# A change to a kernel

A Trainium2 kernel in Tile for eight cores. Each change is traced through the code before it is run; then its result is given, and at the end why.

## The inputs

From the reference program:

~~~python
D_MODEL = 1024
BATCH = 1
SEQ = 1024
DEPTH = 1
CHUNK = 64
N_META = 16
N_HEADS = 8
HEAD_DIM = 64
V_HEAD_DIM = 2 * HEAD_DIM
ATT_QK = N_HEADS * 2 * HEAD_DIM
ATT_V = N_HEADS * V_HEAD_DIM
CONV_CH = D_MODEL
CONV_K = 31
D_FF = 2816
FFN_CONV_K = 3
QB = 128
NEG_INF = -1e30
IN_COLS = 2 * ATT_QK + ATT_V + 2 * CONV_CH + 2 * D_MODEL
kernel_name = "hybrid_diffattn_conformer_conv_stream_block"
_drawn_inputs = setup_float32
def setup_float32(seed: int = 0) -> dict:
    key = jax.random.key(0)
    ks = jax.random.split(key, 24)
    f32 = jnp.float32
    nrm = lambda k, shape, scale: (jax.random.normal(k, shape, f32) * scale)
    gain = lambda k, shape: 1.0 + 0.05 * jax.random.normal(k, shape, f32)
    L = DEPTH
    return {
        "x": nrm(ks[0], (BATCH, SEQ, D_MODEL), 1.0),
        "meta_tokens": nrm(ks[1], (N_META, D_MODEL), 0.5),
        "norm_mix_w": gain(ks[2], (L, D_MODEL)),
        "w_in": nrm(ks[3], (L, D_MODEL, IN_COLS), D_MODEL ** -0.5),
        "lambda_q1": nrm(ks[4], (L, HEAD_DIM), 0.1),
        "lambda_k1": nrm(ks[5], (L, HEAD_DIM), 0.1),
        "lambda_q2": nrm(ks[6], (L, HEAD_DIM), 0.1),
        "lambda_k2": nrm(ks[7], (L, HEAD_DIM), 0.1),
        "subln_w": gain(ks[8], (L, V_HEAD_DIM)),
        "conv_dw_w": nrm(ks[9], (L, CONV_K, CONV_CH), CONV_K ** -0.5),
        "conv_dw_b": nrm(ks[10], (L, CONV_CH), 0.02),
        "conv_ln_w": gain(ks[11], (L, CONV_CH)),
        "conv_ln_b": nrm(ks[12], (L, CONV_CH), 0.02),
        "w_conv_out": nrm(ks[13], (L, CONV_CH, D_MODEL), CONV_CH ** -0.5),
        "w_out": nrm(ks[14], (L, D_MODEL, D_MODEL), D_MODEL ** -0.5),
        "norm_ffn_w": gain(ks[15], (L, D_MODEL)),
        "w_up": nrm(ks[16], (L, D_MODEL, 2 * D_FF), D_MODEL ** -0.5),
        "ffn_dw_w": nrm(ks[17], (L, FFN_CONV_K, 2 * D_FF), FFN_CONV_K ** -0.5),
        "ffn_dw_b": nrm(ks[18], (L, 2 * D_FF), 0.02),
        "w_down": nrm(ks[19], (L, D_FF, D_MODEL), D_FF ** -0.5),
        "norm_final_w": gain(ks[20], (D_MODEL,)),
    }
def setup_float32(seed=0):
    import zlib
    import numpy as np
    out = dict(_drawn_inputs(seed))
    spreads = {}
    factors = {'lambda_k1': 4.194,
     'lambda_q2': 4.465,
     'conv_dw_b': 4.839,
     'conv_ln_w': 2.966,
     'conv_ln_b': 8.0,
     'ffn_dw_b': 4.263,
     'subln_w': 3.628,
     'norm_ffn_w': 2.941}
    for name, (base, spread) in spreads.items():
        noise = np.random.default_rng([zlib.crc32(name.encode()), seed]).standard_normal(out[name].shape)
        drawn = base * np.exp(spread * noise) if base else spread * noise
        out[name] = __import__('jax').numpy.asarray(drawn.astype(out[name].dtype))
    for name, factor in factors.items():
        out[name] = (out[name] * factor).astype(out[name].dtype)
    return out
def setup_inputs():
    return {k: jnp.asarray(v).astype(jnp.bfloat16) for k, v in setup_float32(0).items()}
~~~

## The kernel

This version passes the check below.

~~~python
import concourse.bass as bass
import concourse.tile as tile
from concourse import mybir
from concourse.masks import make_identity
BF = mybir.dt.bfloat16
F32 = mybir.dt.float32
ACT = mybir.ActivationFunctionType
ALU = mybir.AluOpType
AX = mybir.AxisListType
GROUPS = [list(range(8))]
NP = 1040
CHUNKS = [(0, 400), (400, 784), (784, 1040)]
SEC = {"q": 0, "k": 1, "v": 2, "ga": 3, "gb": 4, "gatt": 5, "gconv": 6}
def input_shard_spec():
    ax = ("core_a", "core_b", "hbm")
    return {
        "conv_dw_w": (None, None, ax),
        "conv_dw_b": (None, ax),
    }
def kernel(tc, ins, outs):
    nc = tc.nc
    V, S, G, T, SY = nc.vector, nc.scalar, nc.gpsimd, nc.tensor, nc.sync
    x = ins["x"]
    out = outs[0]
    pid = SY.partition_id()
    from contextlib import ExitStack
    with ExitStack() as es:
        arena = es.enter_context(tc.tile_pool(name="arena", bufs=1))
        const = es.enter_context(tc.tile_pool(name="const", bufs=1))
        work = es.enter_context(tc.tile_pool(name="work", bufs=1))
        small = es.enter_context(tc.tile_pool(name="small", bufs=4))
        att_es = ExitStack()
        dram = es.enter_context(tc.tile_pool(name="dram", bufs=1, space=bass.MemoryType.DRAM))
        rot = att_es.enter_context(tc.tile_pool(name="rot", bufs=2))
        att = att_es.enter_context(tc.tile_pool(name="att", bufs=1))
        psum_es = ExitStack()
        pb = psum_es.enter_context(tc.tile_pool(name="pb", bufs=2, space=bass.MemoryType.PSUM))
        pa_ = psum_es.enter_context(tc.tile_pool(name="pa_", bufs=2, space=bass.MemoryType.PSUM))
        po_ = psum_es.enter_context(tc.tile_pool(name="po_", bufs=1, space=bass.MemoryType.PSUM))
        pf_ = psum_es.enter_context(tc.tile_pool(name="pf_", bufs=1, space=bass.MemoryType.PSUM))
        def psa(shape, dt, name):
            return pa_.tile(shape, dt, name=name, tag="a")
        def pso(shape, dt, name):
            return po_.tile(shape, dt, name=name, tag="o")
        def psf(shape, dt, name):
            return pf_.tile(shape, dt, name=name, tag="f")
        w_co = arena.tile([128, 8, 1024], BF, name="w_co", offset=0)
        w_o = arena.tile([128, 8, 1024], BF, name="w_o", offset=16384)
        nT = arena.tile([128, 8, NP], BF, name="nT", offset=90112)
        wi = {}
        for n, s in SEC.items():
            wi[n] = arena.tile([128, 8, 128], BF, name=f"wi_{n}", offset=106752 + 2048 * s)
        XOFF = 32768
        U4OFF = 121088
        ident = const.tile([128, 128], BF, name="ident")
        make_identity(nc, ident[:])
        ones_inv = const.tile([128, 128], BF, name="ones_inv")
        V.memset(ones_inv[:], 1.0 / 1024)
        identf = const.tile([128, 128], F32, name="identf")
        V.tensor_copy(identf[:], ident[:])
        onesf = const.tile([128, 128], F32, name="onesf")
        V.memset(onesf[:], 1.0)
        eps6 = const.tile([128, 1], F32, name="eps6")
        V.memset(eps6[:], 1e-6)
        warm = const.tile([128, 1], F32, name="warm")
        S.activation(warm[:], eps6[:], ACT.Tanh)
        mhalf = const.tile([128, 1], F32, name="mhalf")
        V.memset(mhalf[:], -0.5)
        def rpow(o, i, eps):
            n = o.shape[0]
            G.tensor_single_scalar(o, i, eps, ALU.add)
            G.tensor_tensor(o, o, mhalf[:n], ALU.pow)
        xt = []
        xm = arena.tile([16, 1024], BF, name="xm", offset=49152)
        SY.dma_start(xm[:], ins["meta_tokens"][:, :])
        vec1 = const.tile([128, 128], BF, name="vec1")
        vec2 = const.tile([128, 128], BF, name="vec2")
        V.memset(vec1[:], 0.0)
        V.memset(vec2[:], 0.0)
        def rows(name, n):
            a = ins[name]
            a = a[0] if len(a.shape) == 2 else a
            return a.rearrange("(r c) -> r c", c=128)
        for j in range(8):
            xt.append(arena.tile([128, 1024], BF, name=f"x{j}", offset=XOFF + 2048 * j))
            (S if j % 2 else SY).dma_start(xt[j][:], x[0, 128 * j:128 * (j + 1), :])
            if j == 1:
                S.dma_start(vec1[0:8, :], rows("norm_mix_w", 8))
        def load_wi(n):
            src = ins["w_in"][0].rearrange("(k p) c -> p k c", p=128)
            SY.dma_start(wi[n][:], src[:, :, bass.ds(pid * 128 + SEC[n] * 1024, 128)])
        for n in ["gb", "ga", "k", "q", "v", "gconv", "gatt"]:
            load_wi(n)
        cw = const.tile([8, 4, 128], BF, name="cw")
        V.memset(cw[:], 0.0)
        wsrc = ins["conv_dw_w"][0]
        SY.dma_start(cw[0:7], wsrc[0:28, :].rearrange("(s r) c -> s r c", r=4))
        SY.dma_start(cw[7:8, 0:3], wsrc[28:31, :].rearrange("(s r) c -> s r c", r=3))
        lam4 = const.tile([128, 4, 64], BF, name="lam4")
        for q, n in enumerate(["lambda_q1", "lambda_k1", "lambda_q2", "lambda_k2"]):
            SY.dma_start(lam4[:, q, :], ins[n][0:1, :].to_broadcast([128, 64]))
        SY.dma_start(vec1[8:16, :], rows("conv_ln_w", 8))
        SY.dma_start(vec1[16:24, :], rows("conv_ln_b", 8))
        SY.dma_start(vec1[24:32, :], rows("norm_ffn_w", 8))
        SY.dma_start(vec1[32:76, :], rows("ffn_dw_b", 44))
        SY.dma_start(vec1[76:77, :], ins["conv_dw_b"][:, :])
        SY.dma_start(vec1[77:78, :], ins["subln_w"][:, :])
        SY.dma_start(vec1[80:124, :], ins["ffn_dw_w"][0, 0].rearrange("(r c) -> r c", c=128))
        SY.dma_start(vec2[0:44, :], ins["ffn_dw_w"][0, 1].rearrange("(r c) -> r c", c=128))
        last_vec = SY.dma_start(vec2[44:88, :], ins["ffn_dw_w"][0, 2].rearrange("(r c) -> r c", c=128))
        man = tc.manual_schedule(engines={mybir.EngineType.PE, mybir.EngineType.Activation, mybir.EngineType.DVE, mybir.EngineType.Pool})
        man.__enter__()
        VC1 = const.tile([128, 128], F32, name="VC1")
        VC2 = const.tile([128, 88], F32, name="VC2")
        wmix = const.tile([128, 8], F32, name="wmix")
        upad = arena.tile([128, 1072], BF, name="upad", offset=129664)
        S1 = work.tile([128, 8, 2, 130], BF, name="S1")
        S2 = work.tile([128, 8, 130], BF, name="S2")
        kT = att.tile([128, NP], BF, name="kT")
        qT = att.tile([128, NP], BF, name="qT")
        sa = att.tile([128, NP], BF, name="sa")
        vx = att.tile([128, 9, 128], BF, name="vx")
        V.memset(upad[:, 0:30], 0.0)
        V.memset(upad[:, 1070:1072], 0.0)
        def norm_A(xtile, n):
            sq = rot.tile([128, 1024], BF, name="sqj", tag="at")
            ss = small.tile([128, 1], F32, name="ss")
            S.activation(sq[:n], xtile[:n], ACT.Square, scale=1.0 / 32, accum_out=ss[:n])
            rs = small.tile([128, 1], F32, name="rs")
            rpow(rs[:n], ss[:n], 1e-6)
            return rs
        def norm_B(xtile, n, rs):
            xn = rot.tile([128, 1024], BF, name="xn")
            V.tensor_scalar(xn[:n], xtile[:n], rs[:n], None, ALU.mult)
            pt = pb.tile([128, 8, 128], BF, name="pt", tag="s")
            for k in range(8):
                T.transpose(pt[:, k, :n], xn[:n, 128 * k:128 * (k + 1)], ident[:n, :n])
            return pt
        def norm_C(pt, n, p0):
            V.tensor_copy(nT[:, :, p0:p0 + n], pt[:, :, :n])
        def scale_wi(n, eng):
            eng.tensor_tensor(wi[n][:], wi[n][:], wmix[:].unsqueeze(2).to_broadcast([128, 8, 128]), ALU.mult)
        PS = [psa, psf, psa, pso]
        alt = [0]
        def pbank(name):
            alt[0] += 1
            return PS[alt[0] % 4]([128, 512], F32, name)
        def proj(n, c, mk=pbank):
            t0, t1 = CHUNKS[c]
            p = mk(f"pj_{n}{c}") if mk is pbank else mk([128, 512], F32, f"pj_{n}{c}")
            for k in range(8):
                T.matmul(p[:, 0:t1 - t0], wi[n][:, k, :], nT[:, k, t0:t1], start=(k == 0), stop=(k == 7))
            return p[:, 0:t1 - t0]
        ths = {}
        def do_gb(c):
            t0, t1 = CHUNKS[c]
            th = rot.tile([128, 400], BF, name="thb")
            S.activation(th[:, 0:t1 - t0], proj("gb", c), ACT.Tanh, scale=0.5)
            ths[c] = th
        def do_ga(c):
            t0, t1 = CHUNKS[c]
            V.scalar_tensor_tensor(upad[:, 30 + t0:30 + t1], ths[c][:, 0:t1 - t0], 1.0, proj("ga", c), ALU.add, ALU.mult)
        def do_k(c):
            t0, t1 = CHUNKS[c]
            V.tensor_copy(kT[:, t0:t1], proj("k", c))
        def do_q(c):
            t0, t1 = CHUNKS[c]
            S.activation(qT[:, t0:t1], proj("q", c), ACT.Copy, scale=0.125)
        xtl = [(xt[0], 128, 16), (xm, 16, 0)] + [(xt[j], 128, 16 + 128 * j) for j in range(1, 8)]
        pvm = psf([128, 8], BF, "pvm")
        rss = [norm_A(xtl[0][0], xtl[0][1])]
        T.transpose(pvm[:], vec1[0:8, :], ident[0:8, 0:8])
        V.tensor_copy(wmix[:], pvm[:])
        after = {3: [(do_gb, 0)], 4: [(do_ga, 0)], 6: [(do_gb, 1)], 7: [(do_ga, 1)]}
        rss.append(norm_A(xtl[1][0], xtl[1][1]))
        pts = [norm_B(xtl[0][0], xtl[0][1], rss[0])]
        for a in range(9):
            if a + 2 < 9:
                rss.append(norm_A(xtl[a + 2][0], xtl[a + 2][1]))
            if a + 1 < 9:
                pts.append(norm_B(xtl[a + 1][0], xtl[a + 1][1], rss[a + 1]))
            if a == 2:
                scale_wi("gb", V)
            norm_C(pts[a], xtl[a][1], xtl[a][2])
            if a == 3:
                scale_wi("ga", V)
            for f, c in after.get(a, []):
                f(c)
        for n in ("k", "q", "v", "gatt", "gconv"):
            scale_wi(n, G)
        U4 = arena.tile([128, 4, 1068], BF, name="U4", offset=U4OFF)
        fence = [None]
        def build_u4(rs):
            for g in range(4):
                for r in rs:
                    o, i = U4[32 * r:32 * r + 32, g, :], upad[32 * g:32 * g + 32, r:r + 1068]
                    if r < 2:
                        V.tensor_copy(o, i)
                    else:
                        fence[0] = SY.dma_start(o, i)
        do_k(0)
        do_q(0)
        do_gb(2)
        do_ga(2)
        build_u4([2, 3])
        do_k(1)
        do_q(1)
        last_u4 = fence[0]
        pv1 = psa([128, 128], BF, "pv1")
        T.transpose(pv1[:], vec1[:], ident[:])
        V.tensor_copy(VC1[:], pv1[:])
        pv2 = psf([128, 128], BF, "pv2")
        T.transpose(pv2[:], vec2[:], ident[:])
        V.tensor_copy(VC2[:], pv2[:, 0:88])
        lnh = const.tile([128, 16], F32, name="lnh")
        V.tensor_single_scalar(lnh[:], VC1[:, 8:24], 0.5, ALU.mult)
        subw = const.tile([128, 1], F32, name="subw")
        V.tensor_single_scalar(subw[:], VC1[:, 77:78], 0.8, ALU.mult)
        wffn = VC1[:, 24:32]
        bff = VC1[:, 32:76]
        cb = VC1[:, 76:77]
        fw = [VC1[:, 80:124], VC2[:, 0:44], VC2[:, 44:88]]
        lp = const.tile([128, 2, 64], F32, name="lp")
        V.tensor_tensor(lp[:], lam4[:, 0::2, :], lam4[:, 1::2, :], ALU.mult)
        ls = const.tile([128, 2], F32, name="ls")
        V.tensor_reduce(ls[:], lp[:], AX.X, ALU.add)
        le = const.tile([128, 2], F32, name="le")
        S.activation(le[:], ls[:], ACT.Exp)
        nlam = const.tile([128, 1], F32, name="nlam")
        V.tensor_scalar(nlam[:], le[:, 1:2], le[:, 0:1], -0.2, ALU.subtract, ALU.add)
        cw4 = const.tile([128, 4, 8], F32, name="cw4")
        pc = psf([128, 4, 8], BF, "pc")
        cwg = const.tile([8, 4, 4, 32], BF, name="cwg")
        V.tensor_copy(cwg[:], cw[:].rearrange("s r (g c) -> s g r c", g=4))
        for g in range(4):
            T.transpose(pc[:, g, :], cwg[:, g].rearrange("s r c -> s (r c)"), ident[0:8, 0:8])
        V.tensor_single_scalar(cw4[:], pc[:], 0.5, ALU.mult)
        m32 = const.tile([128, 32], BF, name="m32")
        V.tensor_copy(m32[0:32], ident[0:32, 0:32])
        for r in range(1, 4):
            V.tensor_copy(m32[32 * r:32 * r + 32], ident[32 * r:32 * r + 32, 32 * r:32 * r + 32])
        WC = const.tile([128, 32, 32], BF, name="WC")
        G.tensor_tensor(WC[:], m32[:].unsqueeze(1).to_broadcast([128, 32, 32]),
                        cw4[:].rearrange("p g s -> p (g s)").unsqueeze(2).to_broadcast([128, 32, 32]), ALU.mult)
        def windows(dst, c):
            t0, t1 = CHUNKS[c]
            lo = max(t0, 16)
            s0 = (lo - 16) // 128
            n = (t1 - lo) // 128
            return dst[:, s0:s0 + n, 2:130], lo - t0
        def v3(p, off, n):
            return p[:, off:off + 128 * n].rearrange("p (n f) -> p n f", f=128)
        def do_v(g, mk):
            kts = [[0, 1, 2, 3], [4, 5, 6, 7], [8]][g]
            p = mk([128, 4, 128], F32, f"pv_{g}")
            for a, kt in enumerate(kts):
                p0 = 16 + 128 * kt if kt < 8 else 0
                for k in range(8):
                    T.matmul(p[:, a, :], nT[:, k, p0:p0 + 128], wi["v"][:, k, :], start=(k == 0), stop=(k == 7))
            (S.copy if g == 1 else V.tensor_copy)(vx[:, kts[0]:kts[-1] + 1, :], p[:, 0:len(kts), :])
        def do_gatt(c):
            t0, t1 = CHUNKS[c]
            S.activation(sa[:, t0:t1], proj("gatt", c, psf), ACT.Tanh, scale=0.5)
            V.tensor_single_scalar(sa[:, t0:t1], sa[:, t0:t1], 1.0, ALU.add)
        def do_gconv(c):
            p = proj("gconv", c, psf)
            dst, off = windows(S1[:, :, 1, :], c)
            S.activation(dst, v3(p, off, dst.shape[1]), ACT.Tanh, scale=0.5)
            if c == 0:
                S.activation(S1[:, 0, 1, 0:2], p[:, 14:16], ACT.Tanh, scale=0.5)
        def do_conv(c):
            t0, t1 = CHUNKS[c]
            n = t1 - t0
            p = psf([128, 512], F32, f"cv{c}")
            for s in range(8):
                for g in range(4):
                    T.matmul(p[32 * g:32 * g + 32, 0:n], WC[:, g * 8 + s, :], U4[:, g, t0 + 4 * s:t0 + 4 * s + n],
                             start=(s == 0), stop=(s == 7), tile_position=(0, 32 * g))
            dst, off = windows(S1[:, :, 0, :], c)
            S.activation(dst, v3(p, off, dst.shape[1]), ACT.Identity, bias=cb)
            if c == 0:
                S.activation(S1[:, 0, 0, 0:2], p[:, 14:16], ACT.Identity, bias=cb)
        R1 = work.tile([128, 8, 2, 130], BF, name="R1", tag="R1")
        def ex1():
            G.tensor_copy(S1[:, 1:8, 0, 0:2], S1[:, 0:7, 0, 128:130])
            G.tensor_copy(S1[:, 1:8, 1, 0:2], S1[:, 0:7, 1, 128:130])
            with tc.collective(replica_groups=GROUPS, shared_outs=[R1[:]], sems=1) as cc:
                inc = cc.remote_dma_broadcast_einops(
                    R1[:].rearrange("p r a f -> p r (a f)"), S1[:].rearrange("p r a f -> p r (a f)"),
                    remote_sem=cc.sems[0], rearrange="R p S f -> S p R f")
                cc.wait_inc(cc.sems[0], inc, acquire=[R1[:]])
        maskq = const.tile([128, 128], BF, name="maskq")
        maskk = const.tile([128, 64], BF, name="maskk")
        G.memset(maskq[:], 0.0)
        for m in range(2):
            G.memset(maskq[64 * m:64 * m + 1, 0:64], -1e30)
        G.memset(maskk[:], 1.0)
        P = [att.tile([128, 1152], BF, name=f"P{a}") for a in range(4)]
        OB = pso([128, 512], F32, "OB")
        OBb = OB[:].bitcast(BF)
        class Tl:
            def __init__(self, n, i):
                self.i, self.buf = i, n % 2
                self.nq, self.q0, self.nk = (16, 0, 0) if i < 0 else (128, 16 + 128 * i, 128 * (i + 1))
                self.n = self.nk + 16
                self.split = self.n > 1024
                self.nt = i + 2
                self.nmx = small.tile([128, 2], F32, name="nmx")
                self.l2 = small.tile([128, 2], F32, name="l2")
                self.cc = small.tile([128, 1], F32, name="cc")
                self.e0 = small.tile([128, 1], F32, name="e0")
                self.D1 = rot.tile([128, 128], BF, name="D1")
                self.ATs = rot.tile([128, 9, 128], BF, name="ATs", tag="at")
                self.oss = small.tile([128, 1], F32, name="oss")
                self.ors = small.tile([128, 1], F32, name="ors")
                self.po = OB[:, 128 * self.buf:128 * self.buf + 128]
                self.pot = OBb[:, 512 + 128 * self.buf:640 + 128 * self.buf]
                self.sp = {}
            def mt(self, m):
                return OB[:, 400 + 16 * m:416 + 16 * m]
            def S(self, m):
                nq, q0, nk = self.nq, self.q0, self.nk
                mm = slice(64 * m, 64 * m + 64)
                sp = self.sp[m] = pb.tile([128, 1024], F32, name=f"s{m}", tag="s")
                G.memset(P[2 * m + self.buf][:nq, self.n:nk + 128], 0.0)
                for k0 in range(0, nk, 512):
                    kn = min(512, nk - k0)
                    T.matmul(sp[:nq, k0:k0 + kn], qT[mm, q0:q0 + nq], kT[mm, 16 + k0:16 + k0 + kn],
                             start=True, stop=k0 + kn < nk, skip_group_check=True)
                if nk:
                    T.matmul(sp[:nq, nk - 64:nk], maskq[mm, :], maskk[mm, :], start=False, stop=True,
                             skip_group_check=True)
                dst = self.mt(m)[:nq] if self.split else sp[:nq, nk:nk + 16]
                T.matmul(dst, qT[mm, q0:q0 + nq], kT[mm, 0:16], start=True, stop=True, skip_group_check=True)
            def mx(self, m):
                nq = self.nq
                nn = self.nk if self.split else self.n
                V.tensor_reduce(self.nmx[:nq, m:m + 1], self.sp[m][:nq, 0:nn], AX.X, ALU.max, negate=True)
                if self.split:
                    nm2 = small.tile([128, 1], F32, name="nm2")
                    V.tensor_reduce(nm2[:], self.mt(m), AX.X, ALU.max, negate=True)
                    V.tensor_tensor(self.nmx[:, m:m + 1], self.nmx[:, m:m + 1], nm2[:], ALU.min)
            def ex(self, m):
                nq = self.nq
                Pm = P[2 * m + self.buf]
                nn = self.nk if self.split else self.n
                S.activation(Pm[:nq, 0:nn], self.sp[m][:nq, 0:nn], ACT.Exp, bias=self.nmx[:nq, m:m + 1],
                             accum_out=self.l2[:nq, m:m + 1])
                if self.split:
                    l3 = small.tile([128, 1], F32, name="l3")
                    S.activation(Pm[:nq, nn:nn + 16], self.mt(m), ACT.Exp, bias=self.nmx[:nq, m:m + 1],
                                 accum_out=l3[:nq])
                    V.tensor_tensor(self.l2[:nq, m:m + 1], self.l2[:nq, m:m + 1], l3[:nq], ALU.add)
            def c0(self):
                nq = self.nq
                V.tensor_tensor(self.cc[:nq], self.l2[:nq, 0:1], nlam[:nq], ALU.mult)
                G.tensor_scalar(self.e0[:nq], self.l2[:nq, 0:1], self.l2[:nq, 0:1], 1e-6, ALU.mult, ALU.mult)
            def d1(self):
                nq = self.nq
                rl = small.tile([128, 1], F32, name="rl")
                V.reciprocal(rl[:nq], self.l2[:nq, 1:2])
                V.tensor_scalar(self.D1[:nq, :nq], ident[:nq, :nq], self.cc[:nq], rl[:nq], ALU.mult, ALU.mult)
            def AT(self, g0, eng):
                nq = self.nq
                gn = min(4, self.nt - g0)
                if gn <= 0:
                    return
                pat = psa([128, 4, 128], F32, "pat")
                for a in range(gn):
                    ks = slice(128 * (g0 + a), 128 * (g0 + a) + 128)
                    T.matmul(pat[:, a, :nq], P[self.buf][:nq, ks], ident[:nq, :nq], start=True, stop=False)
                    T.matmul(pat[:, a, :nq], P[2 + self.buf][:nq, ks], self.D1[:nq, :nq], start=False, stop=True)
                eng(self.ATs[:, g0:g0 + gn, :nq], pat[:, 0:gn, :nq])
            def AV(self):
                nq, nt = self.nq, self.nt
                for kt in range(nt):
                    T.matmul(self.po[:nq, :], self.ATs[:, kt, :nq], vx[:, kt if kt < nt - 1 else 8, :],
                             start=(kt == 0), stop=(kt == nt - 1), skip_group_check=True)
            def sq(self):
                nq = self.nq
                osq = rot.tile([128, 128], F32, name="osq")
                S.activation(osq[:nq], self.po[:nq], ACT.Square, scale=128 ** -0.5, accum_out=self.oss[:nq])
                G.tensor_tensor(self.ors[:nq], self.oss[:nq], self.e0[:nq], ALU.add)
                G.tensor_tensor(self.ors[:nq], self.ors[:nq], mhalf[:nq], ALU.pow)
            def fin(self):
                nq, i = self.nq, self.i
                on = rot.tile([128, 128], BF, name="on")
                V.tensor_scalar(on[:nq], self.po[:nq], self.ors[:nq], None, ALU.mult)
                T.transpose(self.pot[:, :nq], on[:nq, :], ident[:nq, :nq])
                if i < 0:
                    V.scalar_tensor_tensor(S2[:, 0, 0:2], self.pot[:, 14:16], subw[:], sa[:, 14:16], ALU.mult, ALU.mult)
                else:
                    V.scalar_tensor_tensor(S2[:, i, 2:130], self.pot, subw[:], sa[:, self.q0:self.q0 + 128],
                                           ALU.mult, ALU.mult)
        w_in_flight = [last_u4, last_vec]
        def load_w(dst, src):
            d = SY.dma_start(dst, src)
            tc.add_manual_dep(d.ins, w_in_flight[-3 if len(w_in_flight) > 2 else 0].ins.name,
                              mybir.DependencyInfo(mybir.DependencyClass.Sync, mybir.DependencyReason.DATA),
                              reason="pace")
            w_in_flight.append(d)
        for w, n in ((w_co, "w_conv_out"), (w_o, "w_out")):
            src = ins[n][0].rearrange("(k p) c -> p k c", p=128)
            for k in range(0, 8, 2):
                load_w(w[:, k:k + 2, :], src[:, k:k + 2, :])
        wu_src = ins["w_up"][0].rearrange("(k p) c -> p k c", p=128)
        wu = {}
        for b in range(11):
            for h in range(2):
                idx = 2 * b + h
                off = 32768 + 4096 * idx if idx < 14 else 90112 + 4096 * (idx - 14)
                wu[b, h] = arena.tile([128, 8, 256], BF, name=f"wu{idx}", offset=off)
        def load_wu(b):
            for h in range(2):
                load_w(wu[b, h][:], wu_src[:, :, 2816 * h + 256 * b:2816 * h + 256 * (b + 1)])
        for b in range(11):
            load_wu(b)
        b8 = lambda a: a.unsqueeze(1).to_broadcast([128, 8, 130])
        def tstat(p, c, src):
            for o, lo in ((0, 2), (1, 0)):
                for k in range(8):
                    T.matmul(p[:, c + o:c + o + 1], src[:, k, lo:lo + 128], ones_inv[:, 0:1], start=(k == 0), stop=(k == 7))
        def spread(p, col):
            L = work.tile([128, 128], F32, name="L")
            V.tensor_scalar(L[:], onesf[:], col[:, 0:1], None, ALU.mult)
            L2 = work.tile([2, 128], F32, name="L2")
            V.tensor_scalar(L2[:], onesf[0:2, :], col[0:2, 1:2], None, ALU.mult)
            T.matmul(p[:, 2:130], L[:], identf[:], start=True, stop=True)
            T.matmul(p[:, 0:2], L2[:], identf[0:2, 0:2], start=True, stop=True)
        usq = work.tile([128, 8, 130], BF, name="usq", tag="usq")
        z = work.tile([128, 8, 130], F32, name="z", tag="z")
        thz = work.tile([128, 8, 130], BF, name="thz", tag="thz")
        st = work.tile([128, 4], F32, name="st")
        var = work.tile([128, 2], F32, name="var")
        prs = work.tile([128, 2, 130], F32, name="prs")
        def ln1():
            S.activation(usq[:], R1[:, :, 0, :], ACT.Square)
        def ln2():
            pst = psf([128, 4], F32, "pst")
            tstat(pst, 0, R1[:, :, 0, :])
            tstat(pst, 2, usq)
            V.tensor_copy(st[:], pst[:])
            V.tensor_tensor(var[:], st[:, 0:2], st[:, 0:2], ALU.mult)
            V.tensor_tensor(var[:], st[:, 2:4], var[:], ALU.subtract)
            V.tensor_scalar(var[:], var[:], 0.0, 1e-5, ALU.max, ALU.add)
            for a in range(2):
                G.tensor_tensor(var[:, a:a + 1], var[:, a:a + 1], mhalf[:], ALU.pow)
        def ln3():
            V.tensor_tensor(st[:, 0:2], st[:, 0:2], var[:], ALU.mult)
            pr = psf([128, 2, 130], F32, "pr")
            spread(pr[:, 0, :], var)
            spread(pr[:, 1, :], st)
            S.copy(prs[:], pr[:])
        def ln4():
            V.tensor_tensor(z[:], R1[:, :, 0, :], b8(prs[:, 0, :]), ALU.mult)
        def ln5():
            V.tensor_tensor(z[:], z[:], b8(prs[:, 1, :]), ALU.subtract)
            for k in range(8):
                S.activation(z[:, k, :], z[:, k, :], ACT.Identity, scale=lnh[:, k:k + 1], bias=lnh[:, 8 + k:9 + k])
            S.activation(thz[:], z[:], ACT.Tanh)
        def ln6():
            V.scalar_tensor_tensor(usq[:], thz[:], 1.0, z[:], ALU.add, ALU.mult)
        m2 = work.tile([128, 8, 130], BF, name="m2", tag="m2")
        def dmajor(w, rhs, post):
            for n, j0 in enumerate((0, 3, 6)):
                jn = min(3, 8 - j0)
                p = (psa if n % 2 else psf)([128, 3, 130], F32, "dm")
                for a in range(jn):
                    for k in range(8):
                        T.matmul(p[:, a, :], w[:, k, 128 * (j0 + a):128 * (j0 + a + 1)], rhs[:, k, :],
                                 start=(k == 0), stop=(k == 7))
                post(j0, jn, p[:, 0:jn, :])
        def conv_out():
            dmajor(w_co, usq, lambda j, n, p: V.scalar_tensor_tensor(
                m2[:, j:j + n, :], R1[:, j:j + n, 1, :], 1.0, p, ALU.add, ALU.mult))
        hh = dram.tile([16, 1024], BF, name="hh")
        SY.dma_start(hh[0:2, :], ins["meta_tokens"][14:16, :])
        SY.dma_start(hh[2:16, :].rearrange("(s t) d -> s t d", t=2),
                    x[0].rearrange("(s t) d -> s t d", t=128)[0:7, 126:128, :])
        xl = work.tile([128, 1024], BF, name="xl", tag="xl")
        xh = work.tile([2, 1024], BF, name="xh")
        SY.dma_start(xl[:], x[0, bass.ds(pid * 128, 128), :])
        SY.dma_start(xh[:], hh[bass.ds(pid * 2, 2), :])
        xT = work.tile([128, 8, 130], BF, name="xT")
        def local_x():
            pt = psf([128, 8, 128], BF, "ptl")
            for k in range(8):
                T.transpose(pt[:, k, :], xl[:, 128 * k:128 * (k + 1)], ident[:])
            S.copy(xT[:, :, 2:130], pt[:])
            pt2 = psf([128, 8, 2], BF, "ptl2")
            for k in range(8):
                T.transpose(pt2[:, k, :], xh[:, 128 * k:128 * (k + 1)], ident[0:2, 0:2])
            S.copy(xT[:, :, 0:2], pt2[:])
        vcp, scp = V.tensor_copy, S.copy
        order = [7, 6, 5, 4, 3, 2, 1, 0, -1]
        fill = [
            [lambda: do_gatt(0), lambda: do_gatt(1), lambda: do_gatt(2)],
            [lambda: do_conv(0), lambda: do_conv(1), lambda: do_conv(2)],
            [lambda: do_gconv(0), lambda: do_gconv(1), lambda: do_gconv(2)],
            [ex1, local_x],
            [],
            [ln1, ln2],
            [ln3, ln4],
            [ln5, ln6],
            [],
        ]
        do_k(2)
        do_q(2)
        cur = Tl(0, order[0])
        cur.S(0)
        cur.mx(0)
        cur.S(1)
        cur.ex(0)
        do_v(0, psa)
        cur.mx(1)
        cur.ex(1)
        do_v(1, psf)
        do_v(2, psa)
        prev = None
        for n in range(9):
            f = list(fill[n])
            nxt = Tl(n + 1, order[n + 1]) if n < 8 else None
            fl = lambda: f.pop(0)() if f else None
            cur.c0()
            if nxt:
                nxt.S(0)
                nxt.mx(0)
                nxt.S(1)
            cur.d1()
            if nxt:
                nxt.mx(1)
                nxt.ex(0)
            cur.AT(0, scp)
            cur.AT(4, vcp)
            cur.AT(8, vcp)
            if n == 0:
                build_u4([0, 1])
            fl()
            if prev:
                prev.fin()
            if nxt:
                nxt.ex(1)
            cur.AV()
            cur.sq()
            while f:
                fl()
            prev, cur = cur, nxt
        prev.fin()
        V.tensor_copy(S2[:, 1:8, 0:2], S2[:, 0:7, 128:130])
        R2 = work.tile([128, 8, 130], BF, name="R2")
        with tc.collective(replica_groups=GROUPS, shared_outs=[R2[:]], sems=1) as cc:
            inc = cc.remote_dma_broadcast_einops(R2[:], S2[:], remote_sem=cc.sems[0], rearrange="R p S f -> S p R f")
            cc.wait_inc(cc.sems[0], inc, acquire=[R2[:]])
        conv_out()
        man.__exit__(None, None, None)
        mT = work.tile([128, 8, 130], BF, name="mT")
        V.tensor_tensor(mT[:], m2[:], R2[:], ALU.add)
        h2 = work.tile([128, 8, 130], F32, name="h2", tag="z")
        hsq = work.tile([128, 8, 130], BF, name="hsq", tag="usq")
        hw = work.tile([128, 8, 130], F32, name="hw", tag="R1")
        def post_o(j, n, p):
            V.scalar_tensor_tensor(h2[:, j:j + n, :], p, 0.5, xT[:, j:j + n, :], ALU.mult, ALU.add)
            S.activation(hsq[:, j:j + n, :], h2[:, j:j + n, :], ACT.Square)
            V.tensor_tensor(hw[:, j:j + n, :], h2[:, j:j + n, :], wffn[:, j:j + n].unsqueeze(2).to_broadcast([128, n, 130]),
                            ALU.mult)
        dmajor(w_o, mT, post_o)
        pms = psf([128, 2], F32, "pms")
        tstat(pms, 0, hsq)
        r2 = work.tile([128, 2], F32, name="r2")
        V.tensor_single_scalar(r2[:], pms[:], 1e-6, ALU.add)
        for a in range(2):
            G.tensor_tensor(r2[:, a:a + 1], r2[:, a:a + 1], mhalf[:], ALU.pow)
        pr2 = psf([128, 130], F32, "pr2")
        spread(pr2, r2)
        n2 = work.tile([128, 8, 130], BF, name="n2", tag="thz")
        for k in (0, 4):
            V.tensor_tensor(n2[:, k:k + 4, :], hw[:, k:k + 4, :], pr2[:].unsqueeze(1).to_broadcast([128, 4, 130]), ALU.mult)
        hb = work.tile([128, 8, 128], BF, name="hb", tag="m2")
        S.copy(hb[:], h2[:, :, 2:130])
        psum_es.close()
        att_es.close()
        rot = es.enter_context(tc.tile_pool(name="ffn", bufs=2, reuse_waits="tile"))
        wd_src = ins["w_down"][0].rearrange("(i p) c -> p i c", p=128)
        wd = []
        for b in range(11):
            off = 122880 + 4096 * b if b < 3 else 4096 * (b - 3)
            t = arena.tile([128, 2, 1024], BF, name=f"wd{b}", offset=off)
            wd.append(t)
            SY.dma_start(t[:], wd_src[:, 2 * b:2 * b + 2, :])
        wf = const.tile([128, 1024], BF, name="wf")
        SY.dma_start(wf[:], ins["norm_final_w"][:].unsqueeze(0).to_broadcast([128, 1024]))
        with tc.tile_pool(name="pa", bufs=1, space=bass.MemoryType.PSUM) as pa, \
                tc.tile_pool(name="pu", bufs=6, space=bass.MemoryType.PSUM) as pu:
            acc = pa.tile([128, 1024], F32, name="acc")
            for i in range(22):
                b, o = i // 2, 128 * (i % 2)
                p = pu.tile([128, 2, 130], F32, name="up")
                res = []
                for h in range(2):
                    for k in range(8):
                        T.matmul(p[:, h, :], wu[b, h][:, k, o:o + 128], n2[:, k, :], start=(k == 0), stop=(k == 7))
                for h in range(2):
                    ci = 22 * h + i
                    g0 = rot.tile([128, 128], F32, name=f"g0{h}")
                    S.activation(g0[:], p[:, h, 2:130], ACT.Identity, bias=bff[:, ci:ci + 1], scale=fw[2][:, ci:ci + 1])
                    g1 = rot.tile([128, 128], F32, name=f"g1{h}")
                    V.scalar_tensor_tensor(g1[:], p[:, h, 1:129], fw[1][:, ci:ci + 1], g0[:], ALU.mult, ALU.add)
                    g2 = rot.tile([128, 128], F32, name=f"g2{h}")
                    V.scalar_tensor_tensor(g2[:], p[:, h, 0:128], fw[0][:, ci:ci + 1], g1[:], ALU.mult, ALU.add)
                    res.append(g2)
                sg = rot.tile([128, 128], F32, name="sg")
                S.activation(sg[:], res[0][:], ACT.Silu)
                aT = rot.tile([128, 128], BF, name="aT")
                G.tensor_tensor(aT[:], sg[:], res[1][:], ALU.mult)
                for h in range(2):
                    T.matmul(acc[:, 512 * h:512 * h + 512], aT[:], wd[i // 2][:, i % 2, 512 * h:512 * h + 512],
                             start=(i == 0), stop=False, skip_group_check=True)
                if i == 1:
                    for j in range(8):
                        T.matmul(acc[:, 128 * j:128 * j + 128], hb[:, j, :], ident[:], start=False, stop=False,
                                 skip_group_check=True)
            fs = rot.tile([128, 1024], BF, name="fs")
            fss = small.tile([128, 1], F32, name="fss")
            S.activation(fs[:], acc[:], ACT.Square, scale=1.0 / 32, accum_out=fss[:])
            frs = small.tile([128, 1], F32, name="frs")
            rpow(frs[:], fss[:], 1e-6)
            fin = work.tile([128, 1024], BF, name="fin", tag="xl")
            V.scalar_tensor_tensor(fin[:], acc[:], frs[:], wf[:], ALU.mult, ALU.mult)
        fall = arena.tile([128, 8, 1024], BF, name="fall", offset=90112)
        with tc.collective(replica_groups=GROUPS, shared_outs=[fall[:]], sems=1) as cc:
            inc = cc.remote_dma_broadcast_einops(fall[:], fin[:], remote_sem=cc.sems[0], repeat="R p f -> S p R f")
            cc.wait_inc(cc.sems[0], inc, acquire=[fall[:]])
        o3 = out[0].rearrange("(r p) f -> p r f", p=128)
        SY.dma_start(o3[:, 0:4], fall[:, 0:4])
        S.dma_start(o3[:, 4:8], fall[:, 4:8])
~~~

## The check

Each version is built for the chip and then run in the instruction-level simulator with its race detector on. The run must end, and the outputs must be finite and agree with the reference within bounds. A version can fail by a data race, a semaphore race, a deadlock, NaN or inf, wrong values, a read of memory that it has not written, or a refusal by the build. The simulator fills memory that was never written with NaN and refuses most reads of bytes that still belong to an earlier tile. Tile gives a tile its slot at its first write; tiles of one tag take their slots in the order in which the code first writes them, while other ready work may be reordered; a deadlock over slots is found when the kernel is built.

## Change 1, to the kernel above

~~~diff
--- before.py
+++ after.py
@@ -190,19 +190,15 @@
             scale_wi(n, G)
         U4 = arena.tile([128, 4, 1068], BF, name="U4", offset=U4OFF)
         fence = [None]
-        def build_u4(rs):
+        def build_u4():
             for g in range(4):
-                for r in rs:
-                    o, i = U4[32 * r:32 * r + 32, g, :], upad[32 * g:32 * g + 32, r:r + 1068]
-                    if r < 2:
-                        V.tensor_copy(o, i)
-                    else:
-                        fence[0] = SY.dma_start(o, i)
+                for r in range(4):
+                    fence[0] = SY.dma_start(U4[32 * r:32 * r + 32, g, :], upad[32 * g:32 * g + 32, r:r + 1068])
         do_k(0)
         do_q(0)
         do_gb(2)
         do_ga(2)
-        build_u4([2, 3])
+        build_u4()
         do_k(1)
         do_q(1)
         last_u4 = fence[0]
@@ -258,28 +254,35 @@
                 for k in range(8):
                     T.matmul(p[:, a, :], nT[:, k, p0:p0 + 128], wi["v"][:, k, :], start=(k == 0), stop=(k == 7))
             (S.copy if g == 1 else V.tensor_copy)(vx[:, kts[0]:kts[-1] + 1, :], p[:, 0:len(kts), :])
-        def do_gatt(c):
-            t0, t1 = CHUNKS[c]
-            S.activation(sa[:, t0:t1], proj("gatt", c, psf), ACT.Tanh, scale=0.5)
-            V.tensor_single_scalar(sa[:, t0:t1], sa[:, t0:t1], 1.0, ALU.add)
-        def do_gconv(c):
-            p = proj("gconv", c, psf)
-            dst, off = windows(S1[:, :, 1, :], c)
-            S.activation(dst, v3(p, off, dst.shape[1]), ACT.Tanh, scale=0.5)
-            if c == 0:
-                S.activation(S1[:, 0, 1, 0:2], p[:, 14:16], ACT.Tanh, scale=0.5)
-        def do_conv(c):
+        def do_gatt(c, mk=psf):
+            t0, t1 = CHUNKS[c]
+            p = proj("gatt", c, mk)
+            def ev():
+                S.activation(sa[:, t0:t1], p, ACT.Tanh, scale=0.5)
+                V.tensor_single_scalar(sa[:, t0:t1], sa[:, t0:t1], 1.0, ALU.add)
+            return ev
+        def do_gconv(c, mk=psf):
+            p = proj("gconv", c, mk)
+            def ev():
+                dst, off = windows(S1[:, :, 1, :], c)
+                S.activation(dst, v3(p, off, dst.shape[1]), ACT.Tanh, scale=0.5)
+                if c == 0:
+                    S.activation(S1[:, 0, 1, 0:2], p[:, 14:16], ACT.Tanh, scale=0.5)
+            return ev
+        def do_conv(c, mk=psf):
             t0, t1 = CHUNKS[c]
             n = t1 - t0
-            p = psf([128, 512], F32, f"cv{c}")
+            p = mk([128, 512], F32, f"cv{c}")
             for s in range(8):
                 for g in range(4):
                     T.matmul(p[32 * g:32 * g + 32, 0:n], WC[:, g * 8 + s, :], U4[:, g, t0 + 4 * s:t0 + 4 * s + n],
                              start=(s == 0), stop=(s == 7), tile_position=(0, 32 * g))
-            dst, off = windows(S1[:, :, 0, :], c)
-            S.activation(dst, v3(p, off, dst.shape[1]), ACT.Identity, bias=cb)
-            if c == 0:
-                S.activation(S1[:, 0, 0, 0:2], p[:, 14:16], ACT.Identity, bias=cb)
+            def ev():
+                dst, off = windows(S1[:, :, 0, :], c)
+                S.activation(dst, v3(p, off, dst.shape[1]), ACT.Identity, bias=cb)
+                if c == 0:
+                    S.activation(S1[:, 0, 0, 0:2], p[:, 14:16], ACT.Identity, bias=cb)
+            return ev
         R1 = work.tile([128, 8, 2, 130], BF, name="R1", tag="R1")
         def ex1():
             G.tensor_copy(S1[:, 1:8, 0, 0:2], S1[:, 0:7, 0, 128:130])
@@ -360,17 +363,17 @@
                 rl = small.tile([128, 1], F32, name="rl")
                 V.reciprocal(rl[:nq], self.l2[:nq, 1:2])
                 V.tensor_scalar(self.D1[:nq, :nq], ident[:nq, :nq], self.cc[:nq], rl[:nq], ALU.mult, ALU.mult)
-            def AT(self, g0, eng):
+            def AT(self, g0):
                 nq = self.nq
                 gn = min(4, self.nt - g0)
                 if gn <= 0:
-                    return
+                    return lambda eng: None
                 pat = psa([128, 4, 128], F32, "pat")
                 for a in range(gn):
                     ks = slice(128 * (g0 + a), 128 * (g0 + a) + 128)
                     T.matmul(pat[:, a, :nq], P[self.buf][:nq, ks], ident[:nq, :nq], start=True, stop=False)
                     T.matmul(pat[:, a, :nq], P[2 + self.buf][:nq, ks], self.D1[:nq, :nq], start=False, stop=True)
-                eng(self.ATs[:, g0:g0 + gn, :nq], pat[:, 0:gn, :nq])
+                return lambda eng: eng(self.ATs[:, g0:g0 + gn, :nq], pat[:, 0:gn, :nq])
             def AV(self):
                 nq, nt = self.nq, self.nt
                 for kt in range(nt):
@@ -382,11 +385,13 @@
                 S.activation(osq[:nq], self.po[:nq], ACT.Square, scale=128 ** -0.5, accum_out=self.oss[:nq])
                 G.tensor_tensor(self.ors[:nq], self.oss[:nq], self.e0[:nq], ALU.add)
                 G.tensor_tensor(self.ors[:nq], self.ors[:nq], mhalf[:nq], ALU.pow)
-            def fin(self):
-                nq, i = self.nq, self.i
+            def fin_a(self):
+                nq = self.nq
                 on = rot.tile([128, 128], BF, name="on")
                 V.tensor_scalar(on[:nq], self.po[:nq], self.ors[:nq], None, ALU.mult)
                 T.transpose(self.pot[:, :nq], on[:nq, :], ident[:nq, :nq])
+            def fin_b(self):
+                i = self.i
                 if i < 0:
                     V.scalar_tensor_tensor(S2[:, 0, 0:2], self.pot[:, 14:16], subw[:], sa[:, 14:16], ALU.mult, ALU.mult)
                 else:
@@ -455,7 +460,9 @@
             V.tensor_tensor(z[:], R1[:, :, 0, :], b8(prs[:, 0, :]), ALU.mult)
         def ln5():
             V.tensor_tensor(z[:], z[:], b8(prs[:, 1, :]), ALU.subtract)
-            for k in range(8):
+            for k in range(4, 8):
+                V.tensor_scalar(z[:, k, :], z[:, k, :], lnh[:, k:k + 1], lnh[:, 8 + k:9 + k], ALU.mult, ALU.add)
+            for k in range(4):
                 S.activation(z[:, k, :], z[:, k, :], ACT.Identity, scale=lnh[:, k:k + 1], bias=lnh[:, 8 + k:9 + k])
             S.activation(thz[:], z[:], ACT.Tanh)
         def ln6():
@@ -492,20 +499,18 @@
                 T.transpose(pt2[:, k, :], xh[:, 128 * k:128 * (k + 1)], ident[0:2, 0:2])
             S.copy(xT[:, :, 0:2], pt2[:])
         vcp, scp = V.tensor_copy, S.copy
-        order = [7, 6, 5, 4, 3, 2, 1, 0, -1]
+        order = [7, -1, 6, 5, 4, 3, 2, 1, 0]
         fill = [
-            [lambda: do_gatt(0), lambda: do_gatt(1), lambda: do_gatt(2)],
-            [lambda: do_conv(0), lambda: do_conv(1), lambda: do_conv(2)],
-            [lambda: do_gconv(0), lambda: do_gconv(1), lambda: do_gconv(2)],
-            [ex1, local_x],
-            [],
-            [ln1, ln2],
-            [ln3, ln4],
-            [ln5, ln6],
-            [],
+            ([(do_gatt, 2), (do_gatt, 0)], []),
+            ([(do_gatt, 1), (do_conv, 0)], []),
+            ([(do_conv, 1), (do_conv, 2)], []),
+            ([(do_gconv, 0), (do_gconv, 1)], []),
+            ([(do_gconv, 2)], [ex1, local_x]),
+            ([], []),
+            ([], [ln1, ln2]),
+            ([], [ln3, ln4]),
+            ([], [ln5, ln6]),
         ]
-        do_k(2)
-        do_q(2)
         cur = Tl(0, order[0])
         cur.S(0)
         cur.mx(0)
@@ -518,34 +523,45 @@
         do_v(2, psa)
         prev = None
         for n in range(9):
-            f = list(fill[n])
+            fm, fo = fill[n]
             nxt = Tl(n + 1, order[n + 1]) if n < 8 else None
-            fl = lambda: f.pop(0)() if f else None
-            cur.c0()
             if nxt:
                 nxt.S(0)
                 nxt.mx(0)
+            if prev:
+                prev.AV()
+            if nxt:
                 nxt.S(1)
+            cur.c0()
             cur.d1()
+            f1 = fm[0][0](fm[0][1], psf) if fm else None
+            if prev:
+                prev.sq()
             if nxt:
+                nxt.ex(0)
                 nxt.mx(1)
-                nxt.ex(0)
-            cur.AT(0, scp)
-            cur.AT(4, vcp)
-            cur.AT(8, vcp)
-            if n == 0:
-                build_u4([0, 1])
-            fl()
+            e0 = cur.AT(0)
+            e1 = cur.AT(4)
+            e0(scp)
             if prev:
-                prev.fin()
+                prev.fin_a()
+            e1(vcp)
+            cur.AT(8)(vcp)
             if nxt:
                 nxt.ex(1)
-            cur.AV()
-            cur.sq()
-            while f:
-                fl()
+            if f1:
+                f1()
+            if prev:
+                prev.fin_b()
+            if len(fm) > 1:
+                fm[1][0](fm[1][1], psa)()
+            for f in fo:
+                f()
             prev, cur = cur, nxt
-        prev.fin()
+        prev.AV()
+        prev.sq()
+        prev.fin_a()
+        prev.fin_b()
         V.tensor_copy(S2[:, 1:8, 0:2], S2[:, 0:7, 128:130])
         R2 = work.tile([128, 8, 130], BF, name="R2")
         with tc.collective(replica_groups=GROUPS, shared_outs=[R2[:]], sems=1) as cc:
~~~

### Trace

1. The hunks, in the diff's order.
 - `build_u4()` now moves all sixteen U4 blocks by `SY.dma_start`, once, after `do_ga(2)`. The two shifts r = 0 and 1 were DVE copies issued at loop trip 0.
 - `do_gatt`, `do_gconv` and `do_conv` take `mk` and return the evacuation as `ev`. PSUM tags "f" and "a" are touched.
 - `AT` loses its `eng` argument and returns a closure; `pat` is tag "a".
 - `fin` is split into `fin_a` (scale, transpose) and `fin_b` (write S2).
 - `ln5` gives k = 4..7 to `V.tensor_scalar` and k = 0..3 to ACT.
 - `order` becomes `[7, -1, 6, 5, 4, 3, 2, 1, 0]`, `fill` becomes pairs, and `do_k(2)` and `do_q(2)` are removed.
 - The loop delays AV, sq and fin of a tile by one trip; the tail runs them for the last tile.

2. U4. The largest read is r = 3: `upad[..., 3:1071]`, inside 1072 columns. Columns 0:30 and 1070:1072 are memset, and 30:1070 come from `do_ga` over 400, 384 and 256 columns. All three are issued before `build_u4()`, so the source is complete and Tile sees RAW dependencies on one named tile. U4 takes 4*1068*2 = 8544 bytes from 121088 to 129632, below upad at 129664 and starting where the seventh `wi` ends (106752 + 7*2048 = 121088). DMA may cross partitions between source and destination, as the rows 32g to 32r require. `do_conv(0)` first runs at trip 1, far later. Closed.

3. PSUM slots. Could the deferred evacuations deadlock on in-order engines? Trip 0: `f1` holds the single "f" slot from its matmuls until `f1()`. Between them come `AT(0)`, `AT(4)`, `AT(8)`, all tag "a", and no "f" tile. `AT(0)` and `AT(4)` fill the two "a" slots. `e0(scp)` and `e1(vcp)` are issued before `AT(8)`, so the third `pat` waits on `e0`, which sits on ACT behind `nxt.ex(0)`. That activation needs only `nxt.S(0)` and `nxt.mx(0)`, issued earlier on PE and DVE. Then `fm[1]` takes "a" after those copies and evacuates at once. Trip 4 has one `fm` entry, then `local_x` on "f" after `f1()`. No cycle forms.

4. Tag "s" has two slots. Before the loop, tile 0 uses both, and `ex(0)` and `ex(1)` are issued before `nxt.S(0)`. In a middle trip, `nxt.S(1)` waits for `cur.ex(1)`, issued at the end of the previous trip. No later PE result is needed by it. Closed.

5. Does the one-trip delay overwrite state of `prev`? At trip n, `prev.AV()` reads ATs of tile n-1, while `cur.AT` writes ATs of tile n: two slots of "at", and the tile n+1 ATs is not written until trip n+1. P of parity (n+1)%2 is rewritten by `nxt.S(0)` memset and `nxt.ex`; the earlier reader, tile n-1's AT, was issued in trip n-1. `po` and `pot` of tile n-1 occupy the opposite parity from tile n, and tile n+1's `AV` comes only at trip n+2. Small tags have four slots; `e0` of tile n-1 is read at trip n, when at most tile n's has been added. Closed.

6. The new order. Tile -1 has nq = 16, nk = 0, n = 16, nt = 1. Its memset covers `P[:16, 16:128]`, its scores are 16 columns, and `AT(4)` and `AT(8)` return the empty closure. Its `fin_b` at trip 2 reads `sa[:, 14:16]`, chunk 0, written at trip 0. Tile 7's `fin_b` at trip 1 reads `sa[:, 912:1040]`, chunk 2, written by the first fill of trip 0. Tile 6 at trip 3 reads 784:912, also chunk 2; tile 5, at trip 4, follows `do_gatt(1)` of trip 1. `ex1` at trip 4 follows all conv and gconv evacuations. Closed.

7. `ln5`: `V.tensor_scalar` takes `lnh` columns as [128,1] fp32 pointer scalars, of the one dtype that the Trainium skill's page on DVE scalar operands requires, with z in SBUF. The arithmetic is the same multiply and add. The tanh is issued after both halves. Closed.

8. The removed projections. Who now writes kT and qT? `do_k(c)` writes `kT[:, t0:t1]` and `do_q(c)` writes `qT[:, t0:t1]`. CHUNKS are (0, 400), (400, 784), (784, 1040). The remaining calls are `do_k(0)`, `do_q(0)` beside `build_u4()` and `do_k(1)`, `do_q(1)` after it. The `after` table holds only `do_gb` and `do_ga` entries. The new `fill` holds only gatt, conv, gconv, ex1, local_x and the ln functions. Do any of the new lines call chunk 2 elsewhere? The first hunk shows none, the loop hunk shows none, and the text between hunks is unchanged. Columns 784:1040 of both tiles therefore have no writer.

9. The first reader. `cur = Tl(0, 7)`: q0 = 16 + 896 = 912, nk = 1024. `cur.S(0)` issues `T.matmul(sp[:nq, 0:512], qT[mm, 912:1040], kT[mm, 16:528])`. The stationary operand `qT[0:64, 912:1040]` lies entirely within the unwritten range. The next matmul also takes `kT[mm, 528:1040]`, with 784:1040 unwritten. Every schedule meets this, since no later instruction writes those bytes either. kT and qT are tiles of `att`, never filled by memset, so the bytes hold NaN or whatever lay there.

10. Weighing. Slots, ordering and the delayed pipeline close. The certain fault is the loss of `do_k(2)` and `do_q(2)`: the first attention matmul of tile 7 reads qT columns that nothing wrote. NaN in scores and output would be the consequence downstream, but the unwritten read comes first. The forecast is a read of never-written memory.

Verdict before the run: it reads memory that it has not written, or goes out of bounds (chance of passing: 3 in 100).

### Result

The version read memory that it had not written, or went out of bounds.

~~~text
concourse.bass_interp.WorkerFailure: Worker process crashed during simulation: 1 (exit code 1), 2 (exit code 1), 3 (exit code 1), 4 (exit code 1), 5 (exit code 1), 6 (exit code 1), 7 (exit code 1), 8 (exit code 1)
Worker 1 raised RuntimeError: Attempt to read data for sbuf tensor qT_212 (id: 43) accessed memory that's uninitialized
(The other workers' errors are in this exception's `raised`, and on stderr.)
~~~

## Trying a fix

Steps 8 and 9 found this fault: the message's `qT_212` is the `qT` whose columns 784:1040 lost their writer with `do_q(2)`, and `kT` lost the same columns with `do_k(2)`. Both calls must be back before `cur.S(0)`, where `nT` and both scaled weights are ready.

~~~diff
--- before.py
+++ after.py
@@ -512,4 +512,6 @@
             ([], [ln5, ln6]),
         ]
+        do_k(2)
+        do_q(2)
         cur = Tl(0, order[0])
         cur.S(0)
~~~

Chunks 0, 1 and 2 now cover all 1040 columns of `kT` and `qT` before tile 7 reads them. The eleventh and twelfth `pbank` calls take tags "o" and "a"; the first is evacuated before `OB` gets its first write, so its single slot is free. No SBUF space is added. The delayed pipeline could still hide a second fault, but its slots, parities and `sa` chunks check out. Chance of passing: 90 in 100.

The patched version passed the check.

The pass confirms that the two missing projections were the only fault that the check finds in this version; the patched version was not run on a chip. The patch cures the fault and adds no more order than the first reader needs. It takes back only the removal of two calls and keeps the rest of the change. The calls could also stand right after `do_q(1)`, which was not run.

## Why change 1 failed

The rule that decides the case comes from the check: a matmul's read of bytes that no instruction has written is refused. Before the change, the three chunks of `CHUNKS` covered every column of both tiles ahead of the first `S`.

A chip would be harmed too, by the code: the scores would be computed from whatever bytes SBUF held there, and no later instruction writes those columns of `qT` and `kT`. Not run on a chip.

The trace in hindsight. The forecast was right. Steps 8 and 9 decided it.

Step 1 overstates the change in "The loop delays AV, sq and fin of a tile by one trip": the kernel before it already ran `prev.fin()` one trip late, so only AV and sq move by a trip.

The patched version keeps the delayed AV, the deferred evacuations, the DMA-only `build_u4()`, the new `order` and the split `ln5`. Its pass shows that, together, they meet the check in the simulator, which bears out the conclusions of steps 2 to 7 there; no run tested one of them alone.

To carry over. When a change rewrites a schedule and drops calls from the lines around it, list for each tile which index ranges the surviving calls still write, and compare them with the first reader's slice.
